# A change to a kernel

A Trainium2 kernel in raw Bass. Each change is traced through the code before it is run; then its result is given, and at the end why.

## The inputs

From the reference program:

~~~python
D_MODEL = 1024
BATCH = 1
SEQ = 256
DEPTH = 2
D_MIX = D_MODEL
D_RG = D_MIX // 2
RG_BLOCKS = 8
RG_BLOCK_W = D_RG // RG_BLOCKS
CONV_W = 4
RG_C = 8.0
GLA_HEADS = 4
GLA_VD = D_MIX - D_RG
GLA_KD = GLA_VD // 2
GLA_DK = GLA_KD // GLA_HEADS
GLA_DV = GLA_VD // GLA_HEADS
GLA_RANK = 16
GLA_TAU = 16.0
GLA_CHUNK = 64
D_IN = 2 * D_RG + 2 * GLA_KD + 2 * GLA_VD + GLA_RANK
D_FF = 2816
N_EXPERTS = 8
TOP_K = 2
N_DENSE = (DEPTH + 1) // 2
N_MOE = DEPTH // 2
EPS = 1e-6
CHUNK = 64
Q_BLOCK = 128
MLA_HEADS = 8
Q_LORA = 384
KV_LORA = 256
QK_NOPE = 64
QK_ROPE = 32
V_HEAD = 64
ROPE_THETA = 10000.0
MLSTM_HEADS = 8
MLSTM_HEAD_DIM = 64
MLSTM_W = MLSTM_HEADS * MLSTM_HEAD_DIM
MLSTM_CONV = 4
FFN_CONV = 3
MLA_W = MLA_HEADS * V_HEAD
IN_SIZES = (Q_LORA, KV_LORA, QK_ROPE,
            MLSTM_W, MLSTM_W, MLSTM_W, MLSTM_W,
            MLSTM_HEADS, MLSTM_HEADS,
            D_MODEL, D_MODEL)
IN_COLS = sum(IN_SIZES)
_drawn_inputs = setup_inputs
def setup_inputs(seed=0):
    out = dict(first_inputs(seed))
    for name, value in second_inputs(seed + 1).items():
        if name != "x":
            out[name + "_2"] = value
    return out
def setup_inputs(seed=0):
    import zlib
    import numpy as np
    out = dict(_drawn_inputs(seed))
    spreads = {}
    factors = {'rg_conv_b': 4.186,
     'rg_ba': 8.0,
     'rg_bx': 8.0,
     'gla_bg': 3.702,
     'gla_norm_g': 3.716,
     'norm_mix_w_2': 8.0,
     'q_norm_w_2': 8.0,
     'kv_norm_w_2': 8.0,
     'mlstm_conv_b_2': 64.0,
     'mlstm_head_norm_w_2': 8.0,
     'norm_ffn_w_2': 5.994,
     'ffn_conv_b_2': 6.382,
     'final_norm_w_2': 8.128}
    for name, (base, spread) in spreads.items():
        noise = np.random.default_rng([zlib.crc32(name.encode()), seed]).standard_normal(out[name].shape)
        drawn = base * np.exp(spread * noise) if base else spread * noise
        out[name] = __import__('jax').numpy.asarray(drawn.astype(out[name].dtype))
    for name, factor in factors.items():
        out[name] = (out[name] * factor).astype(out[name].dtype)
    return out
~~~

## The kernel

This version passes the check below. Parts that the changes do not touch are left out, as marked.

~~~python
import itertools
from collections import Counter
from contextlib import ExitStack
import numpy as np
import concourse.bass as bass
from concourse import mybir
F32 = mybir.dt.float32
F32R = mybir.dt.float32r
I32 = mybir.dt.int32
U32 = mybir.dt.uint32
ALU = mybir.AluOpType
ACT = mybir.ActivationFunctionType
AX_X = mybir.AxisListType.X
P = 128
T = 256
TB = T // P
DM = 1024
KB = DM // P
EPS = 1e-6
DFF = 2816
EXPERTS = 8
CHUNK_COLS = 256
CHUNKS = DFF // CHUNK_COLS
MODS = 6 * KB
MOD_ENDS = (2 * KB, 4 * KB, 5 * KB, MODS)
RING = 6
SLOT = 2048
ADA_SLOTS = 3
ADA_PER_LAYER = KB * ADA_SLOTS
MIX_RING = 4
SPLIT = frozenset("rgx flow q k v gate g kr cq ckv if qm km vm gmla gml om".split())
MIX = SPLIT | frozenset("wout uqn uqr ukv brmla brml wout2".split())
ADA_AT = [1, 2, 1, 2, 1, 2] + [1] * 15 + [0]
BIG_NEG = -1.0e30
# ... lines 35 to 40 left out
C_ONES, C_IDENT, C_PAIR, C_GLA, C_CAUSAL, C_CHUNKMASK, C_SWAP, C_RESET, C_LT, C_INV, C_RANK = (
    0, 256, 384, 512, 640, 1024, 1408, 1536, 1792, 1856, 1857)
C_COLS = 1985
# ... lines 44 to 53 left out
first_in x_in c_psum route_ready htok_psum htok_sb ada_done ada_used ang atok_psum attT_psum attT_sb att_exp
att_max att_norm att_psum att_y b_ready c8_ready c_act conv1 conv2 conv_a conv_last conv_v cq_sb cq_sq
cqn cqstd cqsum_psum down_done em_row exps_sb flow_sb g_ready gated gates_sb gbc_ready gelu_done gelu_sb
gm_sb h_ready hm_ready k_sb kend_psum kend_sb kr_sb kt_sb lf_abs lf_exp m_rows mb_psum mod_psum mult_sb
norm_mul norm_sq norm_std norm_sum o_psum outT_psum out_sb params q_sb qkm_sb qr_sb rgchain_v rgchain_m
ri_psum rope_ready scores_psum silu_done sp_exp states_sb stored u_ready units_used up_done v_sb
vcol_ready w_arg w_exp wout_psum x_psum x_ready ycat_ready yla_sb yml_ready z_br
# ... lines 61 to 67 stand in the diff
MOE_HI = 4
F0 = {"dense": 0, "conv0": FFN_FB, "conv1": 2 * FFN_FB}
def expert_units():
    full = MOE_CHUNKS - 1
# ... lines 72 to 80 left out
N_UNITS = len(EXPERT_UNITS)
# ... lines 82 to 84 left out
x c ada_w ada_b norm_mix_g norm_ffn_g w_in rg_conv_w rg_conv_b rg_wa rg_ba rg_wx rg_bx rg_lambda gla_wg2
gla_bg gla_norm_g w_out ffn_w1 ffn_w3 ffn_w2 router_w moe_w1 moe_w3 moe_w2 final_g c_2 positions_2 ada_w_2
# ... lines 87 to 91 left out
def constants():
# ... lines 93 to 96 left out
    c[:, C_PAIR:C_PAIR + P] = (r[:, None] // 64) == (r[None, :] // 64)
# ... lines 98 to 100 left out
    c[:, C_CAUSAL:C_CAUSAL + 384] = np.concatenate([tri, np.ones((P, P), np.float32), tri], 1)
    late = np.where((r[:, None] < 64) & (r[None, :] >= 64), BIG_NEG, 0.0)
    c[:, C_CHUNKMASK:C_CHUNKMASK + 384] = np.concatenate([late, np.zeros((P, P)), late], 1)
    half = r % 32
    for out in range(P):
        src = out + 16 if half[out] < 16 else out - 16
        c[src, C_SWAP + out] = -1.0 if half[out] < 16 else 1.0
# ... lines 108 to 117 left out
def unit_plan():
    order = []
    for li in range(2):
        order += [("rgx", li, j) for j in range(2)] + [("flow", li, 0), ("q", li, 0), ("k", li, 0)]
# ... lines 122 to 127 left out
    for li in range(2):
# ... lines 129 to 136 left out
    plan, earlier, split, holder, count, wide = {}, {}, {}, {}, [0] * RING, 0
    for pos, key in enumerate(order):
        mixing = key[0] in MIX
        if pos == 0 or mixing != (order[pos - 1][0] in MIX):
            slot = {"rgx": 1, "kr": key[1]}.get(key[0], MIX_RING)
        count[slot] += {"kr": 4, "if": 2, "uqn": 3, "uqr": 12, "ukv": 4}.get(key[0], 1)
        plan[key], earlier[key] = (slot, count[slot], pos), holder.get(slot)
        holder[slot] = key
        if key[0] in SPLIT:
# ... lines 146 to 154 left out
def two_blocks(nc, d, out):
    order, plan, earlier, split = unit_plan()
    loads_in_order = list(order)
    for li in range(2):
# ... lines 159 to 163 left out
    with ctx:
# ... lines 165 to 173 left out
        ada_acc = sb_at("ada_acc", [P, ADA_SLOTS, SLOT])
        ada_in = sb("ada_in", [P, ADA_SLOTS, SLOT])
        x = sb("x", [P, KB, T])
        h = sb_at("h", [P, KB, T])
        const = sb("const", [P, C_COLS])
        sel = sb("sel", [8, 12 * P])
        vcol = sb("vcol", [P, 8, P])
        gate_w = sb_at("gate_w", [P, 2, 2, 4, P])
        wg2 = sb("wg2", [16, 2, T])
        router = sb("router", [P, KB, EXPERTS])
        gate_b = sb("gate_b", [8, 2, 2])
        c_col = sb("c_col", [P, 2, KB])
        mod = sb("mod", [P, MODS])
# ... lines 187 to 189 left out
        rope_sin = sb("rope_sin", [P, T])
        route = sb("route", [1, 1], I32)
        gate_rows = sb_at("gate_rows", [8, len(GATE_ROWS), T])
        arena = sb_at("arena", [P, 14592])
        bank = [ctx.enter_context(nc.psum_tensor(f"bank{i}", [P, 512], F32)) for i in range(8)]
        def region(start, cols):
            return arena[:, start:start + cols]
        ones = const[:, C_ONES:C_ONES + P]
        ident = const[:, C_IDENT:C_IDENT + P]
# ... lines 199 to 201 left out
        ada_full = [sem(f"ada_full{i}") for i in range(ADA_SLOTS)]
        bank_free = [sem(f"bank_free{i}") for i in range(8)]
        act_chain, dve_chain = sem("act_chain"), sem("dve_chain")
        def rows(w):
            return w.rearrange("(k p) f -> p k f", p=P)
        win1 = [rows(d["w_in"][li]) for li in range(2)]
        win2 = [rows(d["w_in_2"][li]) for li in range(2)]
        cols1 = dict(rgx=0, gate=512, q=1024, k=1280, v=1536, g=2048, flow=2560)
# ... lines 210 to 218 left out
        def ffn_src(names3, li, c):
            w1, w3, w2 = names3
            cs = slice(c * CHUNK_COLS, (c + 1) * CHUNK_COLS)
            return (rows(w1)[:, :, cs], rows(w3)[:, :, cs], rows(w2[cs, :]))
# ... lines 223 to 246 left out
        mix_hi.append(rounded("mix_hi_small", [P, KB * 16], "arena", 13824)[:, :])
# ... lines 248 to 252 left out
        down_hi_conv = (even, rounded("down_hi_conv", [P, DM], "gate_w"))
        MS = {n: region(*v) for n, v in dict(hid=(13312, 512)).items()}
        moe_w_hi = [rounded(f"moe_w_hi{i}", [P, SLOT], "arena", i * SLOT)[:, :] for i in range(3)]
        moe_w_hi.append(rounded("moe_w_hi3", [P, SLOT], "h")[:, :])
# ... lines 257 to 262 left out
        ht_hi = [rounded(f"ht_hi{i}", [P, MOE_WIDE], "gate_w", 1024 * i) for i in range(2)]
        ht_low = [rounded(f"ht_low{i}", [P, MOE_WIDE], "gate_w", 1024 * i + 512) for i in range(2)]
# ... lines 265 to 276 left out
        def param_loads():
            rows_in = PARAM_ROWS.rearrange("p (k f) -> p k f", k=8)
            first = [(c_rows[0:KB, :], d["c"][0].rearrange("(r f) -> r f", f=P)),
                     (c_rows[KB:2 * KB, :], d["c_2"][0].rearrange("(r f) -> r f", f=P)),
                     (const[:, 0:C_PAIR], d["const_table"][:, 0:C_PAIR])]
            loads = [(sel[:, :], d["const_sel"])]
            def pack(i, row, vec):
                n = 1
                for extent in vec.shape:
                    n *= extent
                src = vec.rearrange("(r f) -> r f", f=P) if len(vec.shape) == 1 \
                    else vec.rearrange("t (r f) -> (t r) f", f=P)
                loads.append((rows_in[row:row + n // P, i, :], src))
            for li in range(2):
                for name, key in (("ada_b", "ada_b"), ("norm_mix_g", "norm_mix"), ("norm_ffn_g", "norm_ffn"),
                                  ("rg_conv_w", "conv_w"), ("rg_conv_b", "conv_b"), ("rg_ba", "ba"),
                                  ("rg_bx", "bx"), ("rg_lambda", "lam"), ("gla_bg", "bg"),
                                  ("gla_norm_g", "gla_g")):
                    pack(li, PACK1[key], d[name][li])
                pack(li, PACK1["final"], d["final_g"])
                for name, key in (("ada_b_2", "ada_b"), ("norm_mix_w_2", "norm_mix"),
                                  ("norm_ffn_w_2", "norm_ffn"), ("q_norm_w_2", "q_norm"),
                                  ("kv_norm_w_2", "kv_norm"), ("mlstm_conv_w_2", "conv_w"),
                                  ("mlstm_conv_b_2", "conv_b"), ("mlstm_head_norm_w_2", "head_norm")):
                    pack(2 + li, PACK2[key], d[name][li])
                pack(2 + li, PACK2["final"], d["final_norm_w_2"])
# ... lines 303 to 324 stand in the diff
        @block.sync
        def _(sp):
            def load(key, dst, src):
                if earlier[key] is not None:
                    sp.wait_ge(s["units_used"], plan[earlier[key]][2] + 1)
                sp.dma_start(dst, src).then_inc(slot_full[plan[key][0]], 16)
# ... lines 331 to 338 stand in the diff
                    e, (w, c, part) = key[1], EXPERT_UNITS[key[2]]
                    if w == "w2":
                        r0 = c * MOE_WIDE + part * 2 * P
                        load(key, slot_view(key, 2, DM), rows(d["moe_w2"][0, e, r0:r0 + 2 * P, :]))
                        continue
                    src = rows(d["moe_w1" if w == "w1" else "moe_w3"][0, e])
                    if chunk_blocks(c) * P == MOE_WIDE:
                        cs = slice(c * MOE_WIDE, (c + 1) * MOE_WIDE)
                        load(key, slot_view(key, 4, MOE_WIDE), src[:, 4 * part:4 * part + 4, cs])
                    else:
# ... lines 349 to 357 stand in the diff
                    load(key, slot_view(key, KB, 256), win1[li][:, :, c0:c0 + 256])
                elif kind in ("wout", "wout2"):
                    w = rows(d["w_out" if kind == "wout" else "w_out_2"][li])
                    load(key, slot_view(key, KB, 256), w[:, :, 256 * j:256 * j + 256])
# ... lines 362 to 372 left out
                elif kind == "kr":
                    dst = slot_view(key, KB, P).rearrange("p k (r f) -> p k r f", r=4)
                    for r in range(4):
                        load(key, dst[:, :, r, :], win2[li][:, :, 640:672])
                elif kind == "if":
                    dst = slot_view(key, KB, 16)
                    for n, c0 in enumerate((2720, 2728)):
                        load(key, dst[:, :, 8 * n:8 * n + 8], win2[li][:, :, c0:c0 + 8])
# ... lines 381 to 383 left out
                elif kind == "uqn":
                    dst = slot_view(key, 3, 512).rearrange("p k (h f) -> p k h f", h=8)
                    src = rows(d["w_uq_2"][li]).rearrange("p k (h f) -> p k h f", h=8)
                    for k in range(3):
                        load(key, dst[:, k], src[:, k, :, 0:64])
                elif kind == "uqr":
                    dst = slot_view(key, 3, 256).rearrange("p k (g c e f) -> p k g c e f", g=2, c=2, e=2)
                    src = rows(d["w_uq_2"][li]).rearrange("p k (g e c f) -> p k g c e f", g=2, c=2, e=2)
                    for k in range(3):
                        for g in range(2):
                            for c in range(2):
                                load(key, dst[:, k, g, c], src[:, k, g, c, :, 64:96])
                elif kind == "ukv":
                    dst = slot_view(key, 2, DM).rearrange("p k (w h f) -> p k w h f", w=2, h=8)
                    src = rows(d["w_ukv_2"][li]).rearrange("p k (h w f) -> p k w h f", h=8, w=2)
                    for k in range(2):
                        for w in range(2):
                            load(key, dst[:, k, w], src[:, k, w])
                elif kind in ("brmla", "brml"):
                    w = rows(d["w_br_mla_2" if kind == "brmla" else "w_br_mlstm_2"][li])
                    load(key, slot_view(key, 4, 512), w[:, :, 512 * j:512 * j + 512])
            for tb in range(TB):
                sp.wait_ge(s["out_sb"], 2 * (tb + 1))
                sp.dma_start(out[0, tb * P:(tb + 1) * P, :], region(2560 + tb * DM, DM)).then_inc(s["stored"], 16)
            sp.wait_ge(s["stored"], 16 * TB)
        @block.gpsimd
        def _(pool):
            nc.gpsimd.memset(gate_w[:, :, :, :, :], 0.0).then_inc(s["zeroed"], 1)
            for n in range(4 * ADA_PER_LAYER):
                layer, kb, j = ada_place(n)
                slot = n % ADA_SLOTS
                if n >= ADA_SLOTS:
                    pool.wait_ge(s["ada_used"], n - ADA_SLOTS + 1)
                if n == KB:
                    pool.wait_ge(slot_full[plan[("rgx", 0, 1)][0]], 16)
# ... lines 419 to 422 left out
        def _(pe):
# ... lines 424 to 426 left out
            def need(name, n=1):
                got[name] += n
                pe.wait_ge(s[name], got[name])
            def fill(b, readers=1):
                if fills[b]:
                    pe.wait_ge(bank_free[b], fills[b])
                fills[b] += readers
            def mm(out, lhsT, rhs, start=True, stop=True, inc=None, shared=False):
                ins = nc.tensor.matmul(out, lhsT, rhs, start=start, stop=stop, skip_group_check=shared)
                if inc is not None:
                    ins.then_inc(s[inc], 1)
                elif owed:
                    ins.then_inc(s["units_used"], owed.pop())
                return ins
            def arrive(key):
                slot, count, _ = plan[key]
                pe.wait_ge(slot_full[slot], 16 * count)
            def project(key, b, kbs, moving, blocks, width=256, col=0, per_kb=None, inc=None):
# ... lines 445 to 454 left out
                owed.append(1)
            def split_views(key):
                slot, hi, _ = split_parts(key)
                width = unit_width(key)
                return [w[:, 0:KB * width].rearrange("p (k f) -> p k f", k=KB) for w in (hi, w_low[:, slot, :])]
            def project_first(*units):
# ... lines 461 to 475 left out
                def third(paced, i, kb, last, out, hi, low):
                    if paced:
                        need("h_lo")
                    done = {KB // 2 - 1: "half_used", KB - 1: "units_used"}.get(kb) if last else None
# ... lines 480 to 484 left out
            def project_split(key, b, blocks, cols=P, parts=None):
                hi, low = split_views(key)
                for i in parts or range(blocks):
                    c = slice(i * cols, min((i + 1) * cols, unit_width(key)))
                    out = bank[b][0:c.stop - c.start, i * T:(i + 1) * T]
                    def third(kb):
                        done = {KB // 2 - 1: "half_used", KB - 1: "units_used"}.get(kb) if i == blocks - 1 else None
# ... lines 492 to 498 left out
            def tokens_split(key, outs):
                hi, low = split_views(key)
                for tb, out in enumerate(outs):
                    tokens = slice(tb * P, (tb + 1) * P)
                    for kb in range(KB):
                        if tb == 0 and kb % (KB // 2) == 0:
                            need("split_lo")
                        done = {KB // 2 - 1: "half_used", KB - 1: "units_used"}.get(kb) if tb else None
# ... lines 507 to 511 left out
            def norm_sum():
                fill(1)
                sq = region(0, KB * T).rearrange("p (k t) -> p k t", k=KB)
                for kb in range(KB):
                    if kb % 2 == 0:
                        need("norm_sq")
                    mm(bank[1][:, 0:T], ones, sq[:, kb, :], start=(kb == 0), stop=(kb == KB - 1),
                       inc="norm_sum" if kb == KB - 1 else None)
            def modulation(b, j0, j1):
                for j in range(j0, j1):
# ... lines 522 to 527 stand in the diff
                modulation(0, 0, 2 * KB)
# ... lines 529 to 536 stand in the diff
                nc.tensor.transpose(bank[6][:, 0:2 * KB], c_rows[0:2 * KB, :], ident[0:2 * KB, 0:2 * KB])\
                    .then_inc(s["c_psum"], 1)
                pe.wait_ge(s["x_in"], 16)
                xt = X_TOKENS.rearrange("p (b f) -> p b f", b=TB)
# ... lines 541 to 552 left out
                for i, n in enumerate(sizes):
                    b = i // 4
                    if i % 4 == 0:
                        fill(b)
# ... lines 557 to 562 stand in the diff
                fill(2)
                project_split(("flow", li, 0), 2, 1)
# ... lines 565 to 570 stand in the diff
                       inc="z_loggate" if b2 else None)
                for b in (6, 7):
                    fill(b)
                for j in range(2):
# ... lines 575 to 577 left out
                for g, banks in enumerate(((0, 1), (2, 3))):
                    for b4 in range(4):
                        if b4 % 2 == 0:
                            fill(banks[b4 // 2])
                        mm(bank[banks[b4 // 2]][:, (b4 % 2) * T:(b4 % 2 + 1) * T], gate_w[:, li, g, b4, :],
# ... lines 583 to 636 left out
                for half in range(2):
                    fill(half)
                    mm(bank[half][:, :], ones, M1["osq"][:, half * 512:(half + 1) * 512], inc="headsum_psum")
# ... lines 640 to 651 left out
                if li == 0:
                    need("ada_done")
                    fill(0)
                    modulation(0, 2 * KB, 4 * KB)
                for j, b in enumerate(banks):
# ... lines 657 to 665 left out
                    owed.append(1)
# ... lines 667 to 676 left out
            def mixer2(li):
# ... lines 678 to 687 left out
                for b5 in range(5):
                    c0 = 0 if b5 < 3 else T
                    mm(bank[0][:, c0:c0 + T], ones, csq[:, b5, :], start=b5 in (0, 3), stop=b5 in (2, 4),
# ... lines 691 to 694 left out
                mm(bank[1][:, 0:T], const[:, C_SWAP:C_SWAP + P], M2["kr"], inc="rot_psum")
# ... lines 696 to 702 left out
                for pair in range(4):
# ... lines 704 to 706 left out
                    for kb in range(3):
                        mm(bank[b][:, (pair % 2) * T:(pair % 2 + 1) * T], wn[:, kb, pair * P:(pair + 1) * P],
                           cq[:, kb, :], start=(kb == 0), stop=(kb == 2),
                           inc="z_up" if pair % 2 and kb == 2 else None)
                owed.append(1)
# ... lines 712 to 714 left out
                for g in range(2):
                    for kb in range(3):
                        mm(bank[5][:, g * T:(g + 1) * T], wr[:, kb, g * P:(g + 1) * P], cq[:, kb, :],
                           start=(kb == 0), stop=(kb == 2), inc="z_up" if g and kb == 2 else None)
                owed.append(1)
# ... lines 720 to 983 left out
            def dense_gates():
# ... lines 985 to 988 left out
                ins.then_inc(s["routing_psum"], 1)
# ... lines 990 to 994 left out
            def moe_gathered():
                def prepare(e):
                    pe.wait_ge(s["moe_gather_in"], 2 * e + 2)
                    if e:
                        pe.wait_ge(s["moe_added"], 4 * e)
# ... lines 1000 to 1006 left out
                def spread(e, pairs):
                    if 0 in pairs:
                        pe.wait_ge(s["moe_spread_t"], e + 1)
                        pe.wait_ge(s["moe_y_low"], e + 1)
                    for j in pairs:
                        if j >= 2:
                            pe.wait_ge(s["moe_added"], 4 * e + j - 1)
                        for k in (2 * j, 2 * j + 1):
# ... lines 1015 to 1017 left out
                            mm(out, low, spread_t[e % 2], start=False, inc="moe_spread" if k % 2 else None)
# ... lines 1019 to 1045 left out
                def down_unit(n, e, c, part):
# ... lines 1047 to 1050 left out
                    first, last = c == 0, c == MOE_CHUNKS - 1
                    if part == 0:
                        pe.wait_ge(s["moe_ht_lo"], q + 1)
                        if first and e >= 1:
                            pe.wait_ge(s["moe_y_low"], e)
                    pe.wait_ge(s["moe_hi"], n + 1)
                    for i in range(2):
                        cols = slice((2 * part + i) * P, (2 * part + i + 1) * P)
                        for half in range(2):
                            f = slice(half * 512, (half + 1) * 512)
                            mm(bank[4 + half][:, :], ht_hi[q % 2][:, cols], hi[:, i, f],
                               start=(first and part == 0 and i == 0), stop=False)
# ... lines 1063 to 1091 left out
            def next_modulation():
                pe.wait_ge(s["ada_done"], 5)
                modulation(0, 0, 2 * KB)
            def moe_dense():
                PAIR_BLOCKS = 2 * FFN_FB
                pe.sem_inc(s["dn_down"], 1)
                def unit(pair, i, u):
                    n = i * N_UNITS + u
                    slot, count, _ = plan[("moe", i, u)]
                    pe.wait_ge(slot_full[slot], pair * (2 * N_UNITS // RING * 16) + count * 16)
                    return (MOE_SLOT + n) % RING
                def dense_up(pair, i, c, units):
                    wide = chunk_blocks(c) * P == MOE_WIDE
                    for j in range(chunk_blocks(c)):
                        idx = i * FFN_FB + c * 4 + j
                        pe.wait_ge(s["moe_hid"], pair * PAIR_BLOCKS + (idx + 1))
                        for w in range(2):
                            for kb in range(KB):
# ... lines 1110 to 1114 left out
                                mm(bank[idx % 4][:, w * T:(w + 1) * T], wv[:, kb % kbs, j * P:(j + 1) * P], hk(kb),
                                   start=(kb == 0), stop=(kb == KB - 1),
                                   inc="dn_psum" if w and kb == KB - 1 else None)
                    owed.append(len(units))
                def dense_down(pair, i, c, units, first, last):
                    for j in range(chunk_blocks(c)):
# ... lines 1121 to 1127 left out
                        for k in range(KB):
                            mm(bank[4 + k // 2][:, (k % 2) * T:(k % 2 + 1) * T], wv[:, j % 2, k * P:(k + 1) * P], g,
                               start=(first and c == 0 and j == 0 and k % 2 == 0), stop=last, shared=True,
                               inc="dn_down" if k == KB - 1 else None)
                    owed.append(len(units))
                where = {}
                for u, (w, c, part) in enumerate(EXPERT_UNITS):
                    where.setdefault((w == "w2", c), []).append(u)
                def expert(pair, i, first=False, last=False):
                    dense_up(pair, i, 0, where[(False, 0)])
                    for c in range(1, MOE_CHUNKS):
                        dense_up(pair, i, c, where[(False, c)])
                        dense_down(pair, i, c - 1, where[(True, c - 1)], first, False)
                    dense_down(pair, i, MOE_CHUNKS - 1, where[(True, MOE_CHUNKS - 1)], False, last)
                    if i:
                        pe.wait_ge(s["dn_down"], pair * PAIR_BLOCKS + (PAIR_BLOCKS + 1))
                        while owed:
                            pe.sem_inc(s["units_used"], owed.pop())
                for i in range(2):
                    expert(0, i, first=(i == 0))
# ... lines 1148 to 1162 left out
            mixer1(0)
            norm_sum()
            need("ada_done")
            ffn_modulation()
# ... lines 1167 to 1191 stand in the diff
            for tb in range(TB):
                for g in range(2):
                    b = tb * 2 + g
                    fill(b)
# ... lines 1196 to 1200 left out
        def _(act):
            got = Counter()
            chain = Counter()
            def need(name, n=1):
                got[name] += n
                act.wait_ge(s[name], got[name])
# ... lines 1207 to 1218 left out
            def start():
                for dst, src in FIRST_LOADS:
                    act.dma_start(dst, src).then_inc(s["first_in"], 16)
                for dst, src in PARAM_LOADS[0:ACT_PARAMS]:
                    act.dma_start(dst, src).then_inc(s["params"], 16)
# ... lines 1224 to 1227 left out
                high(("rgx", 0, 0))
# ... lines 1229 to 1231 left out
                high(("rgx", 0, 1))
            def used(key):
                act.wait_ge(s["units_used"], plan[key][2] + 1)
            def high(key):
# ... lines 1236 to 1238 left out
                for half, cols in enumerate(halves):
                    if there and there[0] in SPLIT and half == 0 and unit_width(there) >= unit_width(key):
                        act.wait_ge(s["half_used"], split[there][0] + 1)
# ... lines 1242 to 1244 left out
            def rope():
                need("ang", 2)
                func(rope_sin[:, :], ROPE["ang"], ACT.Sin)
                settle(func(rope_cos[:, :], ROPE["cosa"], ACT.Sin))
                act.sem_inc(s["rope_ready"], 1)
            def split_high(kind, li, chunk):
                if chunk < CHUNKS:
                    for w in range(2):
                        slot, count, _ = plan[(kind + "13"[w], li, chunk)]
                        act.wait_ge(slot_full[slot], 16 * count)
                        func(w_hi[(2 * chunk + w) % 4], ring[:, slot, :], ACT.Copy).then_inc(s["split_hi"], 1)
            def down_rows_high(kind, li, f, f0):
                slot, count, _ = plan[(kind + "2", li, f // 2)]
                if f % 2 == 0:
                    act.wait_ge(slot_full[slot], 16 * count)
                if f >= 2:
                    act.wait_ge(s["down_done"], f0 + f - 1)
                func((down_hi_ffn if kind == "w" else down_hi_conv)[f % 2][:, :],
                     ring[:, slot, (f % 2) * DM:(f % 2 + 1) * DM], ACT.Copy).then_inc(s["rows_hi"], 1)
# ... lines 1264 to 1292 left out
            def mixer1(li):
# ... lines 1294 to 1296 left out
                for g in range(2):
                    used(("rgx", li, g))
# ... lines 1299 to 1333 left out
                for g, (dst, bias) in enumerate(((rr, "ba"), (ii, "bx"))):
                    for half in range(2):
                        need("ri_psum")
                        b = 2 * g + half
                        for i in range(2):
                            b4 = 2 * half + i
                            ins = func(dst[:, b4, :], bank[b][:, i * T:(i + 1) * T], ACT.Sigmoid,
# ... lines 1341 to 1375 left out
            def mixer2(li):
# ... lines 1377 to 1460 left out
                for head in range(8):
# ... lines 1462 to 1465 left out
                    if i:
                        used(beside[unit + 7])
                        dst = M2["gm2"][:, (unit + 2) * 512:(unit + 3) * 512] if unit < 2 else \
# ... lines 1469 to 1505 left out
            def moe_high(n):
                slot, count, _ = plan[("moe", n // N_UNITS, n % N_UNITS)]
                act.wait_ge(slot_full[slot], 16 * count)
# ... lines 1509 to 1522 left out
            def moe_dense():
# ... lines 1524 to 1527 left out
                for idx in range(EXPERTS * FFN_FB):
                    act.wait_ge(s["dn_psum"], 4 + idx + 1)
# ... lines 1530 to 1535 left out
            def moe_gathered():
# ... lines 1537 to 1552 left out
                for e in range(EXPERTS):
                    for i, (w, c, part) in enumerate(EXPERT_UNITS):
# ... lines 1555 to 1558 left out
                        if w == "w2":
                            if part == 0 and c < MOE_CHUNKS - 1:
                                high_turned(q + 1)
                            if c == MOE_CHUNKS - 1:
                                act.wait_ge(s["moe_spread_t"], e + 1)
                                act.wait_ge(s["units_used"], MOE0 + n + 1)
                                for half in range(2):
                                    func(y_hi[:, half * 512:(half + 1) * 512], bank[4 + half][:, :], ACT.Copy,
                                         scale=small[:, 140 + e:141 + e]).then_inc(s["moe_y"], 1)
# ... lines 1568 to 1635 left out
        def _(dve):
            got = Counter()
            chain = Counter()
            def need(name, n=1):
                got[name] += n
                dve.wait_ge(s[name], got[name])
# ... lines 1642 to 1659 left out
            def ada_piece(n):
                layer, kb, j = ada_place(n)
                slot = n % ADA_SLOTS
                dve.wait_ge(ada_full[slot], 16 * (n // ADA_SLOTS + 1))
# ... lines 1664 to 1666 left out
                else:
                    dve.wait_ge(s["ada_used"], n)
                    ins = stt(ada_acc[:, j, :], ada_in[:, slot, :], scalar, ada_acc[:, j, :], ALU.mult, ALU.add)
                ins.then_inc(s["ada_used"], 1)
            def ada_finish(layer, part=ADA_SLOTS):
                dve.wait_ge(s["ada_used"], layer * ADA_PER_LAYER + part * KB)
                dve.sem_inc(s["ada_done"], 1)
            late_pieces = (iter(range(KB, ADA_PER_LAYER)), iter(range(2 * ADA_PER_LAYER, 3 * ADA_PER_LAYER)))
            def late(li, *counts):
                for _ in range(counts[li]):
                    ada_piece(next(late_pieces[li]))
            def modulation(layer, c0, c1, b):
                need("mod_psum", sum(c0 < end <= c1 for end in MOD_ENDS))
                pack = (PACK1, PACK2)[layer // 2]
                v = vcol[:, layer, :]
                ins = tt(mod[:, c0:c1], bank[b][:, c0:c1], v[:, c0:c1], ALU.add)
                tell(ins, None, b)
                for part, name in enumerate(("norm_mix", "norm_ffn")):
                    scales = slice((3 * part + 1) * KB, (3 * part + 2) * KB)
                    if c0 <= scales.start and scales.stop <= c1:
                        settle(stt(scale_a[:, part, :], mod[:, scales], 1.0, v[:, pack[name]:pack[name] + KB],
                                   ALU.add, ALU.mult))
# ... lines 1689 to 1707 left out
            def down_rows_low(kind, li, f, f0):
                dve.wait_ge(s["rows_hi"], f0 + f + 1)
# ... lines 1710 to 1718 left out
            def norm(scale, out, inc, columns=None, mixer=()):
# ... lines 1720 to 1723 left out
                if columns:
                    modulation(*columns)
                scaled(scale, out, inc)
            def start():
# ... lines 1728 to 1747 left out
                dve.wait_ge(s["ada_used"], KB)
                dve.sem_inc(s["ada_done"], 1)
                low(("rgx", 0, 0))
                modulation(0, 0, 2 * KB, 0)
# ... lines 1752 to 1756 left out
            def rope():
                posf, ang, turns, cosa, flag = (ROPE[n] for n in ("posf", "ang", "turns", "cosa", "flag"))
                settle(nc.vector.tensor_copy(posf, rope_sin[:, :].bitcast(I32)))
                settle(ts(ang, posf, const[:, C_INV:C_INV + 1], ALU.mult))
# ... lines 1761 to 1769 left out
            def mixer1(li):
# ... lines 1771 to 1773 left out
                if li:
                    modulation(1, 2 * KB, 4 * KB, 7)
# ... lines 1776 to 1779 left out
                late(li, 1, 1)
                for g in range(2):
                    need("conv1")
                    used(("rgx", li, g))
# ... lines 1784 to 1792 left out
                late(li, 1, 1)
                low(("v", li, 0))
                late(li, 1, 1)
# ... lines 1796 to 1800 left out
                tell(stt(M1["lf"], fx, -1.0, fx, ALU.mult, ALU.max), "lf_abs")
                low(("v", li, 1))
                late(li, 1, 0)
                need("lf_exp")
# ... lines 1805 to 1811 stand in the diff
                                                       M1["lf"][:, b2 * T:(b2 + 1) * T], 0.0, ALU.mult, ALU.add)
                settle(ins)
                bb = M1["bb"].rearrange("p (c t) -> p c t", t=GLA_CHUNK)
                view = lambda name: M1[name].rearrange("p (c t) -> p c t", t=GLA_CHUNK)
                tt(view("qloc"), bb, bb[:, :, GLA_CHUNK // 2 - 1:GLA_CHUNK // 2].to_broadcast([P, 8, GLA_CHUNK]),
                   ALU.subtract)
                tell(stt(view("kend"), bb, -1.0, bb[:, :, GLA_CHUNK - 1:].to_broadcast([P, 8, GLA_CHUNK]),
# ... lines 1819 to 1833 left out
                late(li, 2, 1)
                low(("g", li, 0))
                late(li, 1, 1)
                for half, b in enumerate((7, 0)):
                    need("scores_psum")
                    mask = const[:, C_GLA:C_GLA + P].bitcast(U32).unsqueeze(1).to_broadcast([P, 4, P])
# ... lines 1840 to 1872 left out
                late(li, 1, 1)
                if li == 0:
                    ada_finish(0, 2)
                late(li, 2, 1)
                heads = M1["aa"].rearrange("p (b t) -> p b t", b=4)
                for hh in range(2):
# ... lines 1879 to 1884 left out
                        need("outgate_sb", 2)
                    for pair in range(2):
                        head = 2 * pair + hh
                        ins = tt(heads[:, head, :], M1["on"][:, (2 * hh + pair) * T:(2 * hh + pair + 1) * T],
# ... lines 1889 to 1899 stand in the diff
                late(li, 1, 0)
                if li == 0:
                    ada_finish(0)
            def residual(banks, gate_col, name, beside=None):
# ... lines 1904 to 1914 left out
            def mixer2(li):
                v = vcol[:, 2 + li, :]
                col = lambda name, i: v[:, PACK2[name] + i:PACK2[name] + i + 1]
                modulation(2 + li, 2 * KB, 4 * KB if li else MODS, 7)
                pieces = iter(range(3 * ADA_PER_LAYER, 4 * ADA_PER_LAYER) if li == 0 else ())
                def ada_next(count):
                    for n in itertools.islice(pieces, count):
                        ada_piece(n)
                for b, dst, key, ahead in ((0, M2["cq"][:, 0:512], ("cq", li, 0), ("cq", li, 1)),
# ... lines 1924 to 1927 left out
                    tell(nc.vector.tensor_copy(dst, bank[b][:, 0:dst.shape[1]]), "cq_sb", b)
                low(("qm", li, 0))
                used(("if", li, 0))
                settle(ts(grow("fb"), bank[4][0:8, T:2 * T], gate_b[:, li, 1:2], ALU.add))
# ... lines 1932 to 1935 left out
                one8 = const[0:8, C_ONES:C_ONES + T]
                settle(nc.vector.tensor_tensor_scan(grow("b"), one8, grow("lf"), 0.0, ALU.mult, ALU.add))
                tell(stt(grow("a"), bank[4][0:8, 0:T], gate_b[:, li, 0:1], grow("b"), ALU.add, ALU.subtract), None, 4)
# ... lines 1939 to 1945 left out
                for b5 in range(5):
                    src = M2["cq"][:, b5 * T:(b5 + 1) * T] if b5 < 3 else M2["ckv"][:, (b5 - 3) * T:(b5 - 2) * T]
                    w = col("q_norm", b5) if b5 < 3 else col("kv_norm", b5 - 3)
                    ins = stt(src, src, w, M2["rs"][:, 0:T] if b5 < 3 else M2["rs"][:, T:2 * T],
# ... lines 1950 to 1958 left out
                tell(tt(M2["kr"], bank[1][:, 0:T], rope_sin[:, :], ALU.mult), None, 1)
# ... lines 1960 to 1965 left out
                for g in range(2):
                    sl = slice(g * T, (g + 1) * T)
                    settle(tt(M2["qro"][:, sl], M2["qr"][:, sl], rope_cos[:, :], ALU.mult))
                    ins = tt(M2["qr"][:, sl], bank[3][:, sl], rope_sin[:, :], ALU.mult)
# ... lines 1970 to 1974 left out
                def masked(head):
# ... lines 1976 to 1979 left out
                    tell(stt(M2["prob"][:, o:o + 384], bank[b][:, 0:384], QK_SCALE,
                             const[:, C_CHUNKMASK:C_CHUNKMASK + 384], ALU.mult, ALU.add), None, b)
# ... lines 1982 to 2016 left out
                if li:
                    modulation(3, 4 * KB, MODS, 5)
# ... lines 2019 to 2025 left out
                def weights(head):
# ... lines 2027 to 2031 left out
                    settle(tt(wm, wm, const[:, C_CAUSAL:C_CAUSAL + 384], ALU.mult))
# ... lines 2033 to 2123 left out
            def moe_route():
# ... lines 2125 to 2142 left out
                dve.sem_inc(s["logits_sb"], 1)
# ... lines 2144 to 2178 left out
            def moe_gathered():
# ... lines 2180 to 2196 left out
                def add(e, pairs):
                    for j in pairs:
                        dve.wait_ge(s["moe_spread"], 4 * e + j + 1)
# ... lines 2200 to 2202 left out
                        ins.then_inc(s["moe_added"], 1)
                        if e == EXPERTS - 1:
                            dve.wait_ge(s["moe_added"], 4 * e + j + 1)
# ... lines 2206 to 2210 left out
                for e in range(EXPERTS):
                    for i, (w, c, part) in enumerate(EXPERT_UNITS):
# ... lines 2213 to 2216 left out
                        if w == "w2":
                            if part == 0 and c < MOE_CHUNKS - 1:
                                low_turned(q + 1)
                            if c == MOE_CHUNKS - 1:
                                for half in range(2):
                                    dve.wait_ge(s["moe_y"], 2 * e + half + 1)
# ... lines 2223 to 2225 left out
                                ins.then_inc(s["moe_y_low"], 1)
# ... lines 2227 to 2244 left out
            def moe_dense():
# ... lines 2246 to 2251 left out
                for e in range(EXPERTS):
                    for n in itertools.islice(pieces, 2):
                        ada_piece(n)
                    for c in range(MOE_CHUNKS):
                        for j in range(chunk_blocks(c)):
# ... lines 2257 to 2261 left out
                            if len(done) >= 3:
                                dve.wait_ge(s["dn_down"], done[-2] + 1)
# ... lines 2264 to 2268 left out
                dve.wait_ge(s["dn_down"], EXPERTS * FFN_FB + 1)
# ... lines 2270 to 2353 left out
~~~

## The check

Each version is built for the chip and then run in the instruction-level simulator with its race detector on. The run must end, and the outputs must be finite and agree with the reference within bounds. A version can fail by a data race, a semaphore race, a deadlock, NaN or inf, wrong values, a read of memory that it has not written, or a refusal by the build. The simulator fills memory that was never written with NaN and refuses most reads of bytes that still belong to an earlier tile.

## Change 1, to the kernel above

~~~diff
--- before.py
+++ after.py
@@ -61,7 +61,7 @@
     zeroed headsq_sb headsum_psum outgate_sb scores_sb z_loggate
 heads_psum headstd_sb split_hi split_lo h_lo rot_psum rot_sb down_hi down_lo moe_hi moe_lo moe_silu
 moe_hid moe_turned moe_ht_hi moe_ht_lo moe_hx_psum moe_hx_hi moe_gather_in moe_prep moe_spread_t
-moe_spread moe_added dn_down moe_y moe_y_low routing_psum logits_sb dn_psum z_up mla_sb half_used down_part rows_hi const_in
+moe_spread moe_added dn_down moe_y moe_y_low routing_psum logits_sb dn_psum z_up mla_sb half_used down_part rows_hi later_in
 """
 MOE_WIDE = 512
 MOE_CHUNKS = -(-DFF // MOE_WIDE)
@@ -303,22 +303,22 @@
                 pack(4 + 2 * li, 0, d["ffn_conv_w_2"][li, 0:2])
                 pack(5 + 2 * li, 0, d["ffn_conv_w_2"][li, 2])
                 pack(5 + 2 * li, 2 * FFN_FB, d["ffn_conv_b_2"][li])
-            loads.append((rope_sin[:, :].bitcast(I32), d["positions_2"].to_broadcast([P, T])))
-            loads.append((router[:, :, :], rows(d["router_w"][0])))
+            later = [(const[:, C_PAIR:], d["const_table"][:, C_PAIR:]),
+                     (rope_sin[:, :].bitcast(I32), d["positions_2"].to_broadcast([P, T]))]
+            later.append((router[:, :, :], rows(d["router_w"][0])))
             for li in range(2):
-                loads.append((wg2[:, li, :], d["gla_wg2"][li]))
+                later.append((wg2[:, li, :], d["gla_wg2"][li]))
                 for n in range(2):
-                    loads.append((gate_b[:, li, n:n + 1],
+                    later.append((gate_b[:, li, n:n + 1],
                                   d["mlstm_gate_b_2"][li, 8 * n:8 * n + 8].unsqueeze(1)))
-            first_gate = len(loads)
             for li in range(2):
                 for g, name in enumerate(("rg_wa", "rg_wx")):
                     for hh in range(2):
                         r = slice(64 * hh, 64 * hh + 64)
                         src = d[name][li].rearrange("(b two) d e -> two d b e", two=2)[hh]
-                        loads.append((gate_w[r, li, g, :, r], src))
-            return first, loads, first_gate
-        FIRST_LOADS, PARAM_LOADS, FIRST_GATE_LOAD = param_loads()
+                        later.append((gate_w[r, li, g, :, r], src))
+            return first, loads, later
+        FIRST_LOADS, PARAM_LOADS, LATER_LOADS = param_loads()
         N_PARAMS = len(PARAM_LOADS)
         ACT_PARAMS = 27
         block = ctx.enter_context(nc.Block())
@@ -331,8 +331,6 @@
             sp.dma_start(X_TOKENS.rearrange("p (b f) -> p b f", b=TB), d["x"][0].rearrange("(b p) f -> p b f", p=P))\
                 .then_inc(s["x_in"], 16)
             for n, (dst, src) in enumerate(PARAM_LOADS[ACT_PARAMS:], ACT_PARAMS):
-                if n == FIRST_GATE_LOAD:
-                    sp.wait_ge(s["zeroed"], 1)
                 sp.dma_start(dst, src).then_inc(s["params"], 16)
             for key in loads_in_order:
                 if key[0] == "moe":
@@ -349,9 +347,13 @@
                         load(key, slot_view(key, KB, 256), src[:, :, c * MOE_WIDE:DFF])
                     continue
                 kind, li, j = key
+                if key == ("rgx", 0, 0):
+                    sp.wait_ge(s["ada_used"], KB - ADA_SLOTS)
                 if kind == "flow":
                     if li == 0:
-                        sp.dma_start(const[:, C_PAIR:], d["const_table"][:, C_PAIR:]).then_inc(s["const_in"], 16)
+                        sp.wait_ge(s["zeroed"], 1)
+                        for dst, src in LATER_LOADS:
+                            sp.dma_start(dst, src).then_inc(s["later_in"], 16)
                     load(key, slot_view(key, KB, 16), win1[li][:, :, 2560:2576])
                 elif kind in cols1:
                     c0 = cols1[kind] + 256 * j
@@ -522,6 +524,10 @@
                     piece, c = divmod(j * P, SLOT)
                     mm(bank[b][:, j:j + 1], ada_acc[:, piece, c:c + P], ones[:, 0:1],
                        inc="mod_psum" if j + 1 in MOD_ENDS else None)
+            def keep_busy(count):
+                fill(6, readers=0)
+                for _ in range(count):
+                    mm(bank[6][:, 0:C_PAIR], ones, const[:, 0:C_PAIR])
             def start_modulation():
                 need("ada_done")
                 fill(0)
@@ -529,8 +535,10 @@
             def ffn_modulation():
                 fill(7)
                 modulation(7, 4 * KB, 5 * KB)
+                keep_busy(1)
                 fill(0)
                 modulation(0, 5 * KB, MODS)
+                keep_busy(1)
             def start():
                 pe.wait_ge(s["first_in"], 16 * len(FIRST_LOADS))
                 fill(6)
@@ -557,6 +565,7 @@
                     ins = nc.tensor.transpose(bank[b][:, (i % 4) * P:(i % 4) * P + n], rows_in[0:n, i, :],
                                               ident[0:n, 0:n])
                 ins.then_inc(s["x_psum"], 1)
+                keep_busy(3)
             def mixer1(li):
                 project_first((("rgx", li, 0), 0, 2))
                 project_bank(("rgx", li, 1), 1)
@@ -565,6 +574,8 @@
                 project_bank(("q", li, 0), 3)
                 project_bank(("k", li, 0), 5)
                 need("flow_sb")
+                if li == 0:
+                    need("later_in", 16 * len(LATER_LOADS))
                 fill(4)
                 for b2 in range(2):
                     mm(bank[4][:, b2 * T:(b2 + 1) * T], wg2[:, li, b2 * P:(b2 + 1) * P], M1["flow"][0:16, :],
@@ -1167,25 +1178,36 @@
             ffn("w", 0, 0, start_modulation)
             norm_sum()
             fill(7)
-            modulation(7, 2 * KB, 4 * KB)
+            modulation(7, 2 * KB, 3 * KB)
+            keep_busy(1)
+            modulation(7, 3 * KB, 4 * KB)
+            keep_busy(1)
             mixer1(1)
             norm_sum()
             ffn_modulation()
             moe_route()
             moe()
+            keep_busy(3)
             norm_sum()
             fill(7)
             modulation(7, 2 * KB, 4 * KB)
+            keep_busy(1)
             norm_sum()
-            modulation(7, 4 * KB, MODS)
+            modulation(7, 4 * KB, 5 * KB)
+            keep_busy(1)
+            modulation(7, 5 * KB, MODS)
             mixer2(0)
             norm_sum()
+            keep_busy(4)
             ffn("u", 0, F0["conv0"], start_modulation)
             norm_sum()
             fill(7)
-            modulation(7, 2 * KB, 4 * KB)
+            modulation(7, 2 * KB, 3 * KB)
+            keep_busy(1)
+            modulation(7, 3 * KB, 4 * KB)
             mixer2(1)
             norm_sum()
+            keep_busy(4)
             ffn("u", 1, F0["conv1"])
             norm_sum()
             pe.wait_ge(s["x_ready"], 11 * KB)
@@ -1805,7 +1827,7 @@
                 settle(stt(M1["lf"], fx, 0.0, M1["lf"], ALU.min, ALU.subtract))
                 settle(ts(M1["lf"], M1["lf"], 1.0 / 16.0, ALU.mult))
                 if li == 0:
-                    need("const_in", 16)
+                    need("later_in", 16 * len(LATER_LOADS))
                 for b2 in range(2):
                     ins = nc.vector.tensor_tensor_scan(M1["bb"][:, b2 * T:(b2 + 1) * T],
                                                        const[:, C_RESET:C_RESET + T],
@@ -1889,11 +1911,12 @@
                                  M1["silug"][:, head * T:(head + 1) * T], ALU.mult)
                     tell(ins, "ycat_ready")
                 if li == 0:
+                    late(li, 4)
                     modulation(0, 2 * KB, 4 * KB, 0)
                 def beside(j):
                     if li and j == 0:
                         rope()
-                    late(li, (4, 0, 0, 1)[j], (0, 1, 0, 0)[j])
+                    late(li, (1, 0, 0, 0)[j], (0, 1, 0, 0)[j])
                     if li == 0 and j in (1, 2):
                         split_low("w", 0, 0, (j - 1,))
                 residual((2, 3, 4, 5), 16, "wout_psum", beside)
~~~

### Trace

**Step 1, the hunks in order.**
- Semaphore `const_in` becomes `later_in`.
- `param_loads`: the `const[:, C_PAIR:]`, `rope_sin`, `router`, `wg2`, `gate_b` and `gate_w` loads move to `LATER_LOADS`. `FIRST_GATE_LOAD` goes.
- SP: the `zeroed` wait leaves the parameter loop.
- SP: `("rgx", 0, 0)` now waits on `ada_used`. At `flow` of layer 0, `zeroed` is waited on and the later loads are issued.
- PE: new `keep_busy`, which writes `bank[6][:, 0:384]`.
- `ffn_modulation`: two `keep_busy(1)`.
- PE `start`: `keep_busy(3)`.
- PE `mixer1`: a `later_in` wait.
- PE top level: some modulations are split, with more `keep_busy`, one of them straight after `moe()`.
- DVE `mixer1`: the wait is renamed.
- DVE: four ada pieces move ahead of `modulation(0, 2 * KB, 4 * KB, 0)`.

**Step 2, load counts.** `PARAM_LOADS` keeps `sel` and, per layer, 10+1+8+1+3 = 23 packs: 47 entries. `ACT_PARAMS = 27` leaves 20 for SP. `LATER_LOADS` has 1+1+1, then 2·(1+2) = 6, then 2·2·2 = 8: 17 entries, 272 increments. PE and DVE each wait for 16·17 = 272, the full total, so no partial DMA count can satisfy them. `N_PARAMS` is still taken from `len(PARAM_LOADS)`.

**Step 3, who reads the late bytes.** Does PE read `wg2` or `gate_w` first? `need("later_in", ...)` precedes the `wg2[:, li, ...]` matmuls, and the `gate_w[:, li, g, b4, :]` matmuls follow on the same queue. DVE reads `C_RESET` after its own wait, then `C_GLA`. `rope()` on DVE reads `rope_sin` in layer 1, later on the same queue. `router`, `gate_b` and `C_SWAP` belong to later phases. Shown reads are covered; aliases in the unprinted declarations are left out.

**Step 4, the zeroing.** Pool's memset of `gate_w` increments `zeroed`. SP waits for 1 before any `LATER_LOADS` DMA, so zeroing and the gate DMAs are ordered. The memset is first on Pool and waits on nothing.

**Step 5, can the new SP wait hang?** It needs `ada_used >= 8 - 3 = 5`. Pool loads pieces 0 to 2 freely, and piece 3 after `ada_used` 1. Piece 7 needs 5. Pool's wait on the slot of `("rgx", 0, 1)` comes only at `n == 8`. DVE waits for `ada_used` 8 before `low(("rgx", 0, 0))`, so its first eight pieces do not stand behind that unit. `x` and all SP parameter loads are issued before the wait. On ACT, `high(("rgx", 0, 0))` follows lines 1224-1227, left out. The printed lines show no cycle.

**Step 6, ada pieces.** Layer 0 has late pieces 8 to 23. `ada_finish(0, 2)` needs 16 pieces, leaving 8. Before the change: 2, then 4+0+0+1, then 1 = 8. Now: 2, 4, 1, then 1 = 8. Layer 1 keeps (0,1,0,0). `late(li, 4)` indexes `counts[0]`, as `li == 0`. Do the moved pieces disturb PE's modulation? Columns 16 to 31 are `ada_acc` piece 1; pieces 16 to 23 write piece 2. Separate bytes, and DVE has already raised `ada_done`.

**Step 7, split modulations.** `MOD_ENDS` is 16, 32, 40, 48. `modulation(7, 16, 24)` increments nothing; `(24, 32)` increments once at 32. `(32, 40)` and `(40, 48)` give one each. The totals equal what DVE needs: 1 for columns 16 to 32, and 3 for `mixer2(0)`. Bank 7 keeps the single `fill(7)` before the group.

**Step 8, legality of `keep_busy`.** The output is 384 fp32 columns, 1536 bytes of a 2048-byte bank. `ones` is [128,128] and `const[:, 0:C_PAIR]` is [128,384], both loaded under `first_in`. In `mm`, an owed `units_used` increment may now ride on this matmul. It is later in PE order than the unit's own matmuls, and matmuls complete in order, so the release is still true.

**Step 9, bank 6 readers at most sites.** `fill(6, readers=0)` waits for earlier counted readers and adds none. In `start`, the `c_rows` transpose was preceded by `fill(6)`, so its reader is waited for. The calls inside `ffn_modulation` and after `mixer2` follow `norm_sum()`. Its `need("norm_sq")` comes after the squares of the updated `x`, hence after the residual's PSUM reads. Those sites close on data order as well as on the counter.

**Step 10, the call after `moe()`.** Here `keep_busy(3)` stands before `norm_sum()`. Who may still be reading bank 6? The dense path accumulates in `bank[4 + k // 2]`, banks 4 to 7, with increments on `dn_down`; DVE reads them after `dve.wait_ge(s["dn_down"], EXPERTS * FFN_FB + 1)`. The gathered path tracks its spread with `moe_spread` and `moe_added`, not with `bank_free`: pair `j >= 2` waits for `moe_added >= 4 * e + j - 1`, the read of pair `j - 2`. So two banks alternate. Down sums use banks 4 and 5; the `out` line is left out, but 6 and 7 fit.

**Step 11, last expert by hand.** With e = 7, pair 2 waits for `moe_added` 29 and pair 3 for 30. DVE's reads of pairs 2 and 3 make it 31 and 32. No printed PE line waits for 31 or 32. The visible `add` increments only `moe_added` on its reading instruction. `fill(6)` compares `bank_free[6]` with older fills, so it could pass while DVE reads. `next_modulation` waits for `ada_done` 5 and writes bank 0; its place against the last adds is unseen. The old order put `norm_sum()` first, and its squares of `x` covered bank 6 and bank 7. The added call steps ahead of that cover.

**Step 12, what an overlap means.** The Trainium skill's PSUM page states that a TensorE write and a VectorE access in one bank and quadrant at once raise a collision, whatever the columns. Here the columns overlap too, so it would also be an unordered write after read. Lines 1063-1091 and 1148-1162 could hold a closing wait; they are not printed.

**Step 13, weighing.** Loads, counts, ada pieces and the SP wait hold. The one access without a visible order is `keep_busy(3)` after `moe()`, writing bank 6 against DVE's last expert reads. On the dense path the same gap exists for bank 6. The forecast is a data race in PSUM, tempered by the unprinted end of `moe`.

Verdict before the run: it fails with a data race (chance of passing: 42 in 100).

### Result

The version failed with a data race.

~~~text
PsumBankConflict: PSUM bank conflict (core 0): PE WRITE(bank6) and the earlier DVE READ(bank6) both use PSUM bank 6, partitions 0-31, and nothing orders them: the earlier instruction is DVE instruction #944 and engine PE is only synchronized with DVE instructions through #942.
Prior Instruction I-24302 : DVE TensorScalarPtr out=[dt.float32@x_set+1280:[[2048, 128], [1, 256]]] in=[dt.float32@bank6_set+256:[[512, 128], [1, 256]], dt.float32@mod_set+45:[[48, 128], [1, 1]], dt.float32@x_set+1280:[[2048, 128], [1, 256]]] op0=AluOpType.mult reverse0=False op1=AluOpType.add reverse1=False apply_transpose=False is_tensor_scalar_addr=False is_scalar_tensor_tensor=True is_tensor_tensor_scan=False negate_second_output=False  update:S[moe_added]++1
Current Instruction I-11974 :  PE Matmult wait:S[bank_free6]>=8 out=[dt.float32@bank6_set:[[512, 128], [1, 384]]] in=[dt.float32@const_set:[[1985, 128], [1, 384]], dt.float32@const_set:[[1985, 128], [1, 128]]] start_tensor_calc=True stop_tensor_calc=True tile_size=(128, 128) tile_position=(0, 0) 
~~~

## Trying a fix

Step 11 found this fault. PE `keep_busy(3)` waits only for `bank_free6` >= 8, while DVE instruction #944, the `moe_added` read of `bank6_set+256`, is unordered: PE is synchronized through #942. `norm_sum()` must precede the writes, and its wait serves both paths.

~~~diff
--- before.py
+++ after.py
@@ -1188,6 +1188,6 @@
             moe_route()
             moe()
+            norm_sum()
             keep_busy(3)
-            norm_sum()
             fill(7)
             modulation(7, 2 * KB, 4 * KB)
~~~

The `norm_sq` waits in `norm_sum()` follow the squares of the updated `x`, and those follow the DVE instructions that read bank 6, so the three extra matmuls come after every such read. No semaphore total changes, and `norm_sum()` writes bank 1 as it did before the change. The other calls in the top-level list already stand behind a `norm_sum()`. What remains is a fault in the second block that the first one hid. Chance of passing: 88 in 100.

The patched version passed the check.

The run confirms that the three matmuls, placed behind `norm_sum()`, are ordered after the bank 6 reads; the patched version was not run on a chip. The patch cures the fault. It gives up the filler during the `norm_sq` waits after `moe()`. "`norm_sum()` must precede the writes" is too strong: a PE wait for `moe_added` 32 ending the gathered path would order them too. "serves both paths" rests on left-out lines: the ones that raise `norm_sq` after the experts are not printed for either path, and the message and the pass bear the order out for the gathered one.

## Why change 1 failed

The deciding rule stands in the message and in the Trainium skill's PSUM page: a PE write and a DVE access of one bank and quadrant must be ordered, whatever the columns.

Before the change `norm_sum()` came first. Its `need("norm_sq")` waits covered the squares of the updated `x`, and through them the last expert's reads.

On a chip an overlap raises `PSUM_COLLISION` with wrong read data; here the columns overlap too. Not run.

The trace in hindsight. The trace reached the real cause. Steps 10 and 11 decided it and hold, and step 9's data order is what the repair uses. The result settles that the unprinted lines hold no closing wait on the gathered path, and that pair 2 reads bank 6. Step 6's piece numbering rested on the left-out `ada_place`. Step 13's "the same gap exists for bank 6" on the dense path rested on left-out lines; the message does not show it, and in the patched version `norm_sum()` stands before the write on that path as well.

To carry over. When a filler matmul is added between two phases, list the last readers of its bank and check that a wait, direct or through later work, orders them before the write; a `bank_free` wait that older reads already satisfy does not by itself cover later reads counted on another semaphore such as `moe_added`.
